# A change to a kernel

A Trainium2 kernel in Tile. Each change is traced through the code before it is run; then its result is given, and at the end why.

## The inputs

From the reference program:

~~~python
D_MODEL = 1024
BATCH = 1
SEQ = 256
DEPTH = 2
HEAD_DIM = 64
D_MIX = D_MODEL
GROUP_W = D_MIX // 4
N_HEADS_A = GROUP_W // HEAD_DIM
N_HEADS_B = GROUP_W // HEAD_DIM
N_GROUPS_C = 4
N_GROUPS_D = 4
MOBA_BLOCK = 256
MOBA_TOPK = 3
QBLOCK = 128
ROPE_THETA = 500000.0
ROPE_DIM = HEAD_DIM // 4
SGU_CHUNK = 128
POOL_WINDOWS = (2, 4, 8, 16)
D_FF = 2816
CONV_WIDTH = 3
DN_ALPHA = (2 * DEPTH) ** 0.25
DN_BETA = (8 * DEPTH) ** -0.25
LN_EPS = 1e-5
IN_SIZES = (GROUP_W, GROUP_W, GROUP_W, GROUP_W, GROUP_W, GROUP_W, N_HEADS_B, GROUP_W, GROUP_W, GROUP_W)
IN_SPLITS = tuple(int(s) for s in np.cumsum(IN_SIZES)[:-1])
N_IN = int(sum(IN_SIZES))
CHUNK = 64
DN_HEADS = 8
DN_DK = 128
DN_DV = 128
DN_WIDTH = DN_HEADS * DN_DK
CONV_K = 4
SA_HEADS = 8
SA_HD = 128
SA_WIDTH = SA_HEADS * SA_HD
IDX_HEADS = 8
IDX_HD = 64
TOPK_MAX = 256
Q_BLOCK = 128
XA_HEADS = 4
XA_HD = 256
XA_WIDTH = XA_HEADS * XA_HD
N_MEM = 256
ROPE_DIV = 4
D_FF_2 = ((8 * D_MODEL // 3 + 255) // 256) * 256
def setup_inputs(seed=0):
    out = dict(first_inputs(seed))
    for name, value in second_inputs(seed + 1).items():
        if name != "x":
            out[name + "_2"] = value
    return out
def setup_inputs(seed=0):
    import zlib
    import numpy as np
    out = dict(_drawn_inputs(seed))
    spreads = {}
    factors = {'b_forget': 33.104,
     'sgu_ln_g': 3.576,
     'sgu_ln_b': 5.495,
     'norm_mem_2': 8.0,
     'dn_norm_2': 14.483,
     'norm_final_2': 8.074,
     'norm_ffn_2': 5.857}
    for name, (base, spread) in spreads.items():
        noise = np.random.default_rng([zlib.crc32(name.encode()), seed]).standard_normal(out[name].shape)
        drawn = base * np.exp(spread * noise) if base else spread * noise
        out[name] = __import__('jax').numpy.asarray(drawn.astype(out[name].dtype))
    for name, factor in factors.items():
        out[name] = (out[name] * factor).astype(out[name].dtype)
    return out
~~~

## The kernel

This version passes the check below. Parts that the changes do not touch are left out, as marked.

~~~python
import math
from collections import deque
from contextlib import ExitStack
import numpy as np
import concourse.bass as bass
import concourse.tile as tile
from concourse import mybir
from concourse._compat import with_exitstack
F32 = mybir.dt.float32
F32R = mybir.dt.float32r
I32 = mybir.dt.int32
AF = mybir.ActivationFunctionType
# ... lines 13 to 17 left out
D = 1024
S = 256
KT = 8
DFF = 2816
# ... lines 22 to 24 left out
DQ, DK, DV, DZ, DB, DA = 0, 1024, 2048, 3072, 4096, 4104
SQ, SK, SV, IQ, IK, IW, XQ, GL = 4112, 5136, 6160, 7184, 7696, 7760, 7768, 8792
def _host_consts():
    f = np.float32
    i = np.arange(128)
    ident = np.eye(128, dtype=f)
# ... lines 31 to 69 left out
class Fut:
    def __init__(self):
        self.at = None
        self.val = None
# ... lines 74 to 80 left out
class Order:
# ... lines 82 to 93 left out
    def spawn(self, gen, prio=1):
        def go():
            self.seq += 1
            self.procs.append(Proc(gen, prio, self.seq))
        self.later(go)
# ... lines 99 to 105 left out
    def set(self, f, val=True, extra=0.0):
        p = self.cur
        def go():
            f.at, f.val = max(p.last, self.now) + self.LAT + extra, val
        self.later(go)
    def give(self, name, n=1, extra=0.0):
        p = self.cur
        def go():
            self.tok[name].extend([max(p.last, self.now) + self.LAT + extra] * n)
        self.later(go)
# ... lines 116 to 157 left out
    def run(self):
        while self.procs:
# ... lines 160 to 204 left out
            end = s + cost
# ... lines 206 to 216 left out
class Eng:
    def __init__(self, o, eng, kind):
        self._o, self._e, self._k = o, eng, kind
    def __getattr__(self, name):
        f = getattr(self._e, name)
        o, kind = self._o, self._k
        def call(out, *a, rkeys=None, wkeys=None, **k):
            ins = [x for x in list(a) + [v for q, v in k.items() if q != "accum_out"] if hasattr(x, "tensor")]
            n = _size(out)
            if name in ("tensor_reduce", "bn_stats", "max"):
                n = _size(ins[0])
            ps = out.tensor.name in o.psum or any(x.tensor.name in o.psum for x in ins)
            reads = rkeys if rkeys is not None else [x.tensor.name for x in ins]
            writes = wkeys if wkeys is not None else [out.tensor.name]
            if k.get("accum_out") is not None:
                writes = writes + [k["accum_out"].tensor.name]
            if kind == "V":
                rate = 1.92e3 if name in ("tensor_copy", "tensor_scalar") and not ps else 0.96e3
                o.op("dve", 0.069 + n / rate * (8 if name == "reciprocal" else 1), reads, writes, lambda: f(out, *a, **k))
            else:
                base = (0.052 if ps else 0.094) + n / 1.2e3
                tb = TABLES.get(a[1]) if name == "activation" else None
                def cost():
                    if tb and tb != o.table:
                        o.table = tb
                        return base + 1.28
                    return base
                o.op("act", cost, reads, writes, lambda: f(out, *a, **k))
        return call
class Ten:
# ... lines 247 to 256 left out
    def transpose(self, out, in_, ident):
        self._o.op("pe", 0.109, [in_.tensor.name], [out.tensor.name], lambda: self._e.transpose(out, in_, ident))
@with_exitstack
def stack_kernel(ctx: ExitStack, tc: tile.TileContext, A: dict, out: bass.AP, dbg=None):
    nc = tc.nc
    o = Order()
    V, SC, PE, GP = Eng(o, nc.vector, "V"), Eng(o, nc.scalar, "S"), Ten(o, nc.tensor), nc.gpsimd
    def pool(name, bufs, **k):
        return ctx.enter_context(tc.tile_pool(name=name, bufs=bufs, **k))
    const = pool("const", 1)
    wraw = pool("wraw", NRAW)
    wsp = pool("wsp", NHL)
# ... lines 269 to 274 stand in the diff
        if dbg is not None and name in dbg:
            store(dbg[name][:, t], ap)
    def bank():
        t_ = ps.tile([128, 512], F32, tag="ps", name="ps")
        o.psum.add(t_.tensor.name)
        return t_
    o.new_bank = bank
    o.tok = {"ps": [0.0] * 8, "s2": [0.0] * NS, "raw": [0.0] * NRAW, "hl": [0.0] * NHL}
    ONE = ("ps", 1)
    def slot(shape, name, dt=F32):
        return s2.tile(shape, dt, tag="s2", name=name)
    def S2(n):
        return ("s2", n)
    def r32(ap):
        return ap.bitcast(F32)
    def load(eng, dst, src, us=3.0):
        key = dst.tensor.name
        def go():
            eng.dma_start(dst, src)
            o.ready[key] = max(o.ready.get(key, 0.0), o.now + us)
        o.later(go)
    def store(dst, src):
        o.later(lambda: nc.sync.dma_start(dst, src))
    ident = const.tile([128, 128], F32, name="ident")
    load(nc.sync, ident, A["c_id"])
    xres = [const.tile([128, D], F32, name=f"xres{t}") for t in range(2)]
    load(nc.sync, xres[0], A["x"][0, 0:128, :], 4.0)
# ... lines 302 to 304 left out
    lm = const.tile([128, 7, 128], I32, name="lm")
# ... lines 306 to 308 left out
    def pack(name, ap, per):
        n = 1
        for d in ap.shape:
            n *= d
        flat = bass.AP(tensor=ap.tensor, offset=ap.offset, ap=[[128, n // 128], [1, 128]])
        for i in range(n // 128 // per):
            pcols[f"{name}{i}"] = row[0] + i * per
        spans.append((row[0], flat))
        row[0] += n // 128
    pack("pscale", A["pool_scale"], 2)
# ... lines 319 to 324 stand in the diff
    pack("c4", A["conv_w_2"], 24)
    pack("bg", A["b_gate_2"], 8)
    nslot = -(-row[0] // 128)
    pcol = const.tile([128, nslot, 128], F32, name="pcol")
    pcolf = pcol.rearrange("p a b -> p (a b)")
    def pc(name, i, n=1):
        a = pcols[name] + i
        return pcolf[:, a:a + n]
    def bcast(ap1, n, offset=0):
        return bass.AP(tensor=ap1.tensor, offset=ap1.offset + offset, ap=[[0, 128], [1, n]])
    def small_bc(name, ap1, n):
        t_ = const.tile([128, n], F32, name=name)
        load(GP, t_, bcast(ap1, n))
        return t_
# ... lines 339 to 341 left out
    bforg = small_bc("bforg", A["b_forget"], 8)
    def params():
        n = -(-nslot // 4)
        yield S2(n)
        prow = [slot([128, 4, 128], "prow") for _ in range(n)]
        V.memset(prow[-1], 0.0)
        for r0, ap2 in spans:
            m, done = ap2.shape[0], 0
            while done < m:
                s_, p_ = divmod(r0 + done, 128)
                k = min(m - done, 128 - p_)
                load(GP, prow[s_ // 4][p_:p_ + k, s_ % 4, :], ap2[done:done + k, :], 8.0)
                done += k
        for i in range(n):
            yield [prow[i]]
            k = min(4, nslot - 4 * i)
            p = yield ONE
            p = p.rearrange("p (a b) -> p a b", b=128)
            for j in range(k):
                PE.transpose(p[:, j, :], prow[i][:, j, :], ident)
# ... lines 362 to 364 left out
        o.give("s2", n)
    alog = small_bc("alog", A["a_log_2"], 16)
    dtb = small_bc("dtb", A["dt_bias_2"], 16)
    dnn = small_bc("dnn", A["dn_norm_2"], 256)
    load(GP, lm, A["c_lm"], 20.0)
    def rsqrt(y, v, n):
        t_ = small.tile([128, n], F32, tag=f"rs{n}", name="rs")
        V.tensor_scalar(t_.bitcast(I32), v.bitcast(I32), 1, None, op0=ALU.logical_shift_right)
        V.tensor_scalar(y.bitcast(I32), t_.bitcast(I32), -1.0, float(0x5F3759DF), op0=ALU.mult, op1=ALU.add)
        for _ in range(3):
# ... lines 375 to 380 stand in the diff
        d = small.tile([128, n], F32, tag=f"lp_d{n}", name="lp_d")
        m = small.tile([128, n], F32, tag=f"lp_m{n}", name="lp_m")
        SC.activation(a, x_, AF.Abs)
        SC.activation(a, a, AF.Exp, scale=-1.0)
        yield [a]
        V.tensor_scalar(u, a, 1.0, None, op0=ALU.add)
        V.tensor_scalar(d, u, -1.0, None, op0=ALU.add)
        V.tensor_scalar(m, d, 0.0, None, op0=ALU.is_equal)
        V.tensor_tensor(d, d, m, op=ALU.add)
# ... lines 390 to 392 left out
        V.tensor_tensor(u, u, a, op=ALU.mult)
        V.tensor_tensor(u, u, d, op=ALU.mult)
        V.tensor_tensor(m, m, a, op=ALU.mult)
        V.tensor_tensor(dst, u, m, op=ALU.add)
    def split(hi, lo, src):
        SC.copy(hi, src)
        V.tensor_tensor(lo, src, r32(hi), op=ALU.subtract)
    stream = []
    weights = []
    class W:
        def __init__(self, parts, kt, n):
            self.parts, self.kt, self.n = parts, kt, n
            self.raw, self.got = Fut(), Fut()
            weights.append(self)
    def wcols(ap, n=256):
        return W([(ap, 0, n)], KT, n)
    def wrows(ap):
        return W([(ap, 0, D)], 2, D)
    def loader():
        for i, w in enumerate(weights):
            yield ("raw", 1)
            if i == 1:
                load(nc.sync, xres[1], A["x"][0, 128:256, :], 8.0)
            if i == 2:
                load(nc.sync, cst, A["c_f32"], 13.0)
            w.t_raw = wraw.tile([128, w.kt, w.n], F32, tag="raw", name="raw")
# ... lines 419 to 422 left out
    class Split:
        def __init__(self):
            self.at = {"hi": 0, "lo": 0}
        def prio(self, which):
            return lambda: -0.5 if self.at[which] <= state["used"] + 1 else 0.7
        def run(self, which):
            for i, w in enumerate(weights):
                self.at[which] = i
                if which == "hi":
                    yield w.raw
                    yield ("hl", 1)
                    w.hi = wsp.tile([128, w.kt, w.n], F32R, tag="hi", name="whi")
                    w.lo = wsp.tile([128, w.kt, w.n], F32R, tag="lo", name="wlo")
                    w.name = w.hi.tensor.name
# ... lines 437 to 453 left out
    def sub(pair, k, ts=slice(None)):
        hi, lo = pair
        return hi[k // 2][:, k % 2, ts], lo[k // 2][:, k % 2, ts]
    def prod3(p, ah, al, bh, bl, first, last):
        PE.matmul(p, ah, bh, start=first, stop=False, dep=False)
        PE.matmul(p, ah, bl, start=False, stop=False, dep=False)
        PE.matmul(p, al, bh, start=False, stop=last, dep=False)
    class X:
        def __init__(self):
            self.f = [Fut(), Fut()]
            self.pair = None
        def new(self, name):
            self.pair = ([slot([128, 2, S], name + "h", F32R) for _ in range(4)],
                         [slot([128, 2, S], name + "l", F32R) for _ in range(4)])
            return self
    def upto(w, k):
        def f():
            t_ = 0.0
            for k0, key in getattr(w, "cuts", [(0, "")]):
                if k0 < k:
                    if key not in o.ready:
                        return None
                    t_ = max(t_, o.ready[key])
# ... lines 477 to 483 left out
    def run_fm(w, x, cb, m=256):
        p = yield ONE
        q = p.rearrange("p (f t) -> p f t", f=2)
        yield x.f
        using(w)
        for f in range(max(1, m // 128)):
            mm_ = min(128, m)
            for k0 in range(0, KT, 4):
                yield upto(w, k0 + 4)
                for k in range(k0, k0 + 4):
                    c = slice(f * 128, f * 128 + mm_)
                    xh, xl = sub(x.pair, k)
                    prod3(q[:mm_, f, :], w.hi[:, k, c], w.lo[:, k, c], xh, xl, k == 0, k == KT - 1)
        o.give("hl", 1)
        o.spawn(cb(q), 0)
# ... lines 499 to 504 left out
    def run_tm(ws, x, cbs):
        ps_ = []
        for w in ws:
            p = yield ONE
            ps_.append(p.rearrange("p (t n) -> p t n", t=2))
        for t in range(2):
            yield x.f[t]
            for w, p, cb in zip(ws, ps_, cbs):
                using(w)
                yield from half_tm(p[:, t, :], t, w, x)
                if t == 1:
                    o.give("hl", 1)
                    o.spawn(cb(p), 0)
    def run_tm_wide(w, x, cb):
        ps_ = []
        using(w)
        for t in range(2):
            p = yield ONE
            yield x.f[t]
            yield from half_tm(p[:, :w.n], t, w, x)
            ps_.append(p)
        o.give("hl", 1)
        o.spawn(cb(ps_), 0)
    class KAcc:
        def __init__(self, n):
            self.n, self.i, self.acc = n, 0, None
            self.f = [Fut(), Fut()]
    def run_k(ks, chunks):
        if ks.acc is None:
            b = yield ("ps", 4)
            ks.acc = [b[:2], b[2:]]
        base = ks.i
        ks.i += len(chunks)
        for t in range(2):
            for j, (w, hf) in enumerate(chunks):
                hi, lo = yield hf
                using(w)
                for k in range(2):
                    yield upto(w, k + 1)
                    a, b = hi[:, k, t * 128:t * 128 + 128], lo[:, k, t * 128:t * 128 + 128]
                    first, last = base + j == 0 and k == 0, base + j == ks.n - 1 and k == 1
                    for ph in range(3):
                        for h in range(2):
                            c = slice(h * 512, h * 512 + 512)
                            PE.matmul(ks.acc[t][h], b if ph == 2 else a, (w.lo if ph == 1 else w.hi)[:, k, c],
                                      start=first and ph == 0, stop=last and ph == 2, dep=False)
                if t == 1:
                    o.give("hl", 1)
                    o.give("s2", 2)
            if base + len(chunks) == ks.n:
                o.set(ks.f[t])
    def add(gen):
        stream.append(gen)
    def run_stream():
        for g in stream:
            yield from g
    def call(fn):
        fn()
        return
        yield
    def turn(src):
        yield [src]
        p = yield ONE
        p = p.rearrange("p (f t) -> p f t", f=2)
        for f in range(2):
            for t in range(2):
# ... lines 571 to 598 stand in the diff
        s1 = small.tile([128, 1], F32, tag="ss1", name="ss1")
        rs = small.tile([128, 1], F32, tag="rstd", name="rstd")
        for h in range(2):
# ... lines 602 to 618 stand in the diff
                load(nc.sync, mt[h], A["mem_2"][0, t * 128:t * 128 + 128, h * 512:h * 512 + 512], 6.0)
            yield mt
            xn = [slot([128, 512], "xn") for _ in range(2)]
            yield from rms_scale(xn, mt)
            for q in range(2):
                yield [xn[q]]
                p = yield ONE
                p = p.rearrange("p (k t) -> p k t", k=4)
                for k in range(4):
                    PE.transpose(p[:, k, :], xn[q][:, k * 128:k * 128 + 128], ident)
                yield [p]
# ... lines 630 to 652 stand in the diff
            if not filler:
                return
            l, u = filler.pop(0)
            def put(p, l=l, u=u):
                yield S2(1)
                yield [p]
                st = slot([128, 2, 256], "mst")
                SC.copy(st, p)
# ... lines 661 to 672 stand in the diff
        pi = small.tile([128, 2], I32, tag="posi", name="posi", bufs=1)
        for t in range(2):
            load(GP, pi[:, t:t + 1], A["positions_2"][0, t * 128:t * 128 + 128].rearrange("(p o) -> p o", o=1))
        pf = small.tile([128, 2], F32, tag="posf", name="posf", bufs=1)
        ang = small.tile([128, 2, 24], F32, tag="ang", name="ang", bufs=1)
        n_ = small.tile([128, 2, 24], F32, tag="angn", name="angn", bufs=1)
# ... lines 679 to 685 left out
        def parts(x_, k):
            o_, left = [], x_
            for _ in range(k):
                e = math.floor(math.log2(left))
                q = 2.0 ** (e - 5)
                c_ = math.floor(left / q) * q
                o_.append(c_)
                left -= c_
            return o_
        TWO_PI = 2 * math.pi
        for step, k in ((TWO_PI * 4096, 8), (TWO_PI, 8)):
            V.tensor_scalar(n_, ang, float(np.float32(1.0 / step)), magic, op0=ALU.mult, op1=ALU.add)
# ... lines 698 to 700 left out
        pif = float(np.float32(math.pi))
        V.tensor_scalar(n_, ang, pif, None, op0=ALU.is_gt)
        V.scalar_tensor_tensor(ang, n_, -TWO_PI, ang, op0=ALU.mult, op1=ALU.add)
        V.tensor_scalar(n_, ang, -pif, None, op0=ALU.is_lt)
        V.scalar_tensor_tensor(ang, n_, TWO_PI, ang, op0=ALU.mult, op1=ALU.add)
        yield [ang]
        SC.activation(sn, ang, AF.Sin)
        SC.activation(hs, ang, AF.Sin, scale=0.5)
        yield [hs]
        V.tensor_tensor(hs, hs, hs, op=ALU.mult)
# ... lines 711 to 717 left out
    def rope(x_, tab, nh, half):
# ... lines 719 to 721 left out
        def tb(lo, hi):
            return tab[:, :, None, lo:hi].to_broadcast([128, 2, nh, hi - lo])
# ... lines 724 to 727 left out
    def acq(n):
        yield S2(n)
    def hold(f, own=True):
        def cb(p):
            if own:
                yield S2(1)
            yield [p]
            t_ = slot([128, 2, 256], "hold")
            SC.copy(t_, p)
            o.give("ps")
            o.set(f, t_)
        return cb
    def roped(f, tab, nh, half, own=True):
        def cb(p):
            yield S2(2 if own else 1)
            yield [p]
            s_ = slot([128, 2, 256], "rp")
            SC.copy(s_, p)
            o.give("ps")
            yield [s_]
            rope(s_.rearrange("p t (h d) -> p t h d", h=nh), tab, nh, half)
            p2 = yield from turn(s_)
            t_ = slot([128, 2, S], "rpT")
            SC.copy(t_, p2)
            o.give("ps")
            o.give("s2", 1)
            o.set(f, t_)
        return cb
    def attn2(scores, addm, scale, v_of, put):
        Pt = [slot([128, 2, 128], "P0"), slot([128, 2, 256], "P1")]
        for t in range(2):
# ... lines 759 to 762 left out
            p = yield ONE
# ... lines 764 to 767 left out
            V.scalar_tensor_tensor(P_, p, scale, addm(t), op0=ALU.mult, op1=ALU.add)
# ... lines 769 to 771 left out
            for i in range(2):
                SC.activation(P_[:, i, :], P_[:, i, :], AF.Exp, bias=nm[:, i:i + 1], accum_out=sm[:, i:i + 1])
# ... lines 774 to 777 left out
        for i in range(2):
            yield [Pt[1]]
            p = yield ONE
            PE.transpose(p[:, 0:128], Pt[0][:, i, :], ident)
            PE.transpose(p[:, 128:256], Pt[1][:, i, 0:128], ident)
            PE.transpose(p[:, 256:384], Pt[1][:, i, 128:256], ident)
            yield [p]
            pT = slot([128, 384], "pT")
            SC.copy(pT, p[:, 0:384])
            o.give("ps")
            yield [pT]
# ... lines 789 to 798 stand in the diff
                gb.append(t_)
        if x is not None:
# ... lines 801 to 807 stand in the diff
            for h in range(2):
                V.scalar_tensor_tensor(s_[h], xres[t][:, h * 512:h * 512 + 512], ALPHA, ks.acc[t][h], op0=ALU.mult, op1=ALU.add)
                V.bn_stats(st[:, h, :], s_[h])
# ... lines 811 to 838 stand in the diff
            for h in range(2):
                c = slice(h * 512, h * 512 + 512)
                V.tensor_tensor(xres[t][:, c], xres[t][:, c], ks.acc[t][h], op=ALU.add)
            o.give("ps", 2)
            o.set(f[t])
            show(name, t, xres[t])
    def first_block(l, xT, x_next):
        win = A["w_in"][l]
        pw = small.tile([128, 2, 64], F32, tag="pw", name="pw", bufs=2)
        spill = small.tile([128, 4, 16], F32, tag="spill", name="spill", bufs=1)
        yT = [Fut() for _ in range(4)]
        def new_y():
            return slot([128, 2, S], "yh", F32R), slot([128, 2, S], "yl", F32R)
        def small_attn(fq, fk, fv, addm, q, nfree):
# ... lines 853 to 855 left out
            yield S2(2)
            y = new_y()
            for par in range(2):
                add_ = (yield from addm(par)) if addm else None
                yield S2(4)
                b = yield ONE
# ... lines 862 to 865 left out
                def put(i):
                    return yp[r, i, :]
                    yield
                def am(t):
# ... lines 870 to 872 left out
                    return m[:, None, :].to_broadcast([128, 2, 128 * (t + 1)])
                yield from attn2(scores, am, 0.125, lambda k, i: v_[:, k, (2 * i + par) * 64:(2 * i + par) * 64 + 64], put)
                yield [yp]
                split(y[0][r], y[1][r], yp[r])
                o.give("ps")
                o.give("s2", 4 + (2 if addm else 0))
            o.give("s2", nfree)
            o.set(yT[q], y)
        fb = [Fut() for _ in range(3)]
        gates = {}
        def b_v(ps_):
            yield S2(1)
            yield ps_
            vb = slot([128, 2, 260], "vb")
            for t in range(2):
                SC.copy(vb[:, t, :], ps_[t][:, :260])
            o.give("ps", 2)
            o.set(fb[2], vb)
# ... lines 891 to 896 left out
            yield from log1pexp(lp, flf, 8)
# ... lines 898 to 988 left out
        def c_u(p):
# ... lines 990 to 1001 left out
            for g in range(4):
                V.scalar_tensor_tensor(gu[:, :, g * 64:g * 64 + 64], pm[:, g], pc(f"sgub{l}", g), gu[:, :, g * 64:g * 64 + 64],
                                       op0=ALU.add, op1=ALU.mult)
            o.give("ps")
            p2 = yield from turn(gu)
            y = new_y()
            split(y[0], y[1], p2)
            o.give("ps")
            o.give("s2", 3)
            o.set(yT[2], y)
        f_band = Fut()
        def bands():
            yield S2(2)
            band = slot([128, 4, 128], "band")
            load(GP, band, A["c_band"][0:128])
            band1 = slot([128, 4, 128], "band1")
            load(GP, band1, A["c_band"][128:256])
            load(GP, spill, A["c_spill"])
            load(GP, pw, A["pool_w"][l].rearrange("(a b) c d -> (b c) a d", b=2))
            o.set(f_band, (band, band1))
        def d_p(p):
            yield S2(4)
            yield [p]
            dp = slot([128, 2, 256], "dp")
            SC.copy(dp, p)
# ... lines 1027 to 1029 left out
            b = yield ONE
            pp = b.rearrange("p (f t) -> p f t", f=2)
            for g in range(4):
                q = pp[(g % 2) * 64:(g % 2) * 64 + 64, g // 2, :]
# ... lines 1034 to 1037 left out
            yield [pp]
            pld = slot([128, 2, 256], "pld")
            SC.copy(pld, pp)
            o.give("ps")
            yield [pld]
            b = yield ONE
            pp = b.rearrange("p (f t) -> p f t", f=2)
            for g in range(4):
                r = slice((g % 2) * 64, (g % 2) * 64 + 64)
                PE.matmul(pp[r, g // 2, :], pw[r, g // 2, :], pld[r, g // 2, :], start=True, stop=True)
            yield [pp]
            V.tensor_tensor(pld, pp, pc(f"pscale{l}", 0, 2)[:, :, None].to_broadcast([128, 2, 256]), op=ALU.mult)
            o.give("ps")
            y = new_y()
            split(y[0], y[1], pld)
            o.give("s2", 4)
            o.set(yT[3], y)
        add(call(lambda: (o.spawn(sgu_w(), 4), o.spawn(bands(), 4))))
        if l == 0:
            add(call(lambda: (o.spawn(params(), 4), o.spawn(mem_norm(), 5))))
        add(run_tm([wcols(win[:, 1796:2052])], xT, [c_v]))
        add(run_tm([wcols(win[:, 1540:1796])], xT, [c_u]))
        add(run_tm([wcols(win[:, 2052:2308])], xT, [d_p]))
# ... lines 1061 to 1066 stand in the diff
        ch = [(wrows(wo[c * 256:c * 256 + 256, :]), yT[c]) for c in (0, 1, 2, 3)]
        add(run_k(ks1, ch[0:1]))
# ... lines 1069 to 1076 stand in the diff
        hs = [Fut() for _ in range(11)]
# ... lines 1078 to 1085 stand in the diff
                    SC.activation(c_[:, f, :], p[:, f, :], AF.Identity, bias=pc(f"cb{l}", ft), scale=pc(f"cw{3 * l + 2}", ft))
                    for j, sh in ((1, 1), (0, 2)):
                        V.scalar_tensor_tensor(c_[:, f, sh:], p[:, f, :S - sh], pc(f"cw{3 * l + j}", ft), c_[:, f, sh:],
                                               op0=ALU.mult, op1=ALU.add)
                o.give("ps")
                cvs[i, s_] = c_
                if s_ == 0:
                    yield [c_]
                    SC.activation(c_, c_, AF.Silu)
                    return
                yield S2(2)
                g = cvs[i, 0]
                V.tensor_tensor(g, g, c_, op=ALU.mult)
                h = slot([128, 2, S], "hh", F32R), slot([128, 2, S], "hl", F32R)
                split(h[0], h[1], g)
                o.give("s2", 2)
                o.set(hs[i], h)
            return cb
# ... lines 1104 to 1119 stand in the diff
        add(call(lambda: o.spawn(norm_in(f_in, f"nmix{l}", hT), 0)))
        nt = small.tile([128, 2, 88], F32, tag="nt", name="nt", bufs=1)
        beta = small.tile([128, 2, 8], F32, tag="beta", name="beta", bufs=1)
        ga = small.tile([128, 2, 8], F32, tag="ga", name="ga", bufs=1)
        gc = small.tile([128, 2, 8], F32, tag="gc", name="gc", bufs=1)
        egl = small.tile([128, 8], F32, tag="egl", name="egl", bufs=1)
        eg1 = small.tile([128, 8], F32, tag="eg1", name="eg1", bufs=1)
        f_nt, f_g, f_z = Fut(), Fut(), Fut()
        def narrow(p):
            yield S2(1)
            yield [p]
            nf = slot([128, S], "nf")
            SC.copy(nf[:88, :], p[:88, 0, :])
            o.give("ps")
            yield [nf]
            p = yield ONE
            for t in range(2):
                PE.transpose(p[:, t * 88:t * 88 + 88], nf[:88, t * 128:t * 128 + 128], ident[:88, :88])
# ... lines 1138 to 1140 left out
            o.give("s2", 1)
            o.set(f_nt)
# ... lines 1143 to 1148 left out
            yield from log1pexp(lp, gaf, 16)
# ... lines 1150 to 1156 left out
            p = yield ONE
# ... lines 1158 to 1162 left out
            V.tensor_tensor(egl, p[:, 16:24], gc[:, 0, :], op=ALU.subtract)
# ... lines 1164 to 1167 left out
            o.set(f_g)
        fiq = [Fut(), Fut()]
        f_mask = Fut()
        def index():
            yield f_nt
            iw = small.tile([128, 2, 8], F32, tag="iw", name="iw", bufs=1)
            V.tensor_scalar(iw, nt[:, :, 80:88], float(8 ** -0.5 * 64 ** -0.5), None, op0=ALU.mult)
            ik = small.tile([128, 2, 2, 64], F32, tag="ik", name="ik", bufs=1)
            ikT = small.tile([128, S], F32, tag="ikT", name="ikT", bufs=1)
# ... lines 1177 to 1224 left out
        odT.pair = ([None] * 4, [None] * 4)
# ... lines 1226 to 1247 left out
        def delta(g, fk, fq, fv, fz):
            ts = [slice(0, 128), slice(128, 256)]
# ... lines 1250 to 1455 left out
        def delta_units(g):
            fk, fq, fv, fz = Fut(), Fut(), Fut(), Fut()
            dst, vdst, gate_z, proc, vals = delta(g, fk, fq, fv, fz)
            for base, d, f in ((DK, dst(0), fk), (DQ, dst(1), fq), (DV, vdst, fv)):
                c0 = base + g * 256
# ... lines 1461 to 1463 left out
            c0 = DZ + g * 256
            add(run_tm([wcols(win[:, c0:c0 + 256])], hT, [gate_z]))
        osX = X()
        osX.pair = ([None] * 4, [None] * 4)
        f_os = [Fut() for _ in range(4)]
        def sel(g, fk, fq, fv):
# ... lines 1470 to 1477 left out
            def put(i):
# ... lines 1479 to 1491 left out
        def sel_units(g):
            fk, fq, fv = Fut(), Fut(), Fut()
            for base, f in ((SK, fk), (SQ, fq)):
                c0 = base + g * 256
                add(run_tm([wcols(win[:, c0:c0 + 256])], hT, [roped(f, rope2[:, :, 0:64], 2, 16, False)]))
            c0 = SV + g * 256
# ... lines 1498 to 1500 left out
        oxX.pair = ([None] * 4, [None] * 4)
        f_ox = [Fut() for _ in range(4)]
        def mematt(h, fq):
            mk = slot([128, 2, S], "mk")
            mv = slot([128, 2, 256], "mv")
# ... lines 1506 to 1546 left out
        def branch(i, ox, fs, first, f_m=None):
            for u in range(4):
                fg = Fut()
                def gate(p, u=u, fg=fg):
                    yield S2(1)
                    yield [p]
                    gt = slot([128, 2, S], "gt")
                    for f in range(2):
                        SC.activation(gt[:, f, :], p[:, f, :], AF.Sigmoid, bias=pc(f"bg{3 * l + i}", 2 * u + f))
                    o.give("ps")
                    o.set(fg, gt)
                def merge(p, u=u, fg=fg):
                    gt = yield fg
                    if first:
                        yield S2(1)
                        mg[u] = slot([128, 2, S], "mg")
# ... lines 1563 to 1569 left out
                    o.give("s2", 1)
                    if f_m:
                        yield S2(2)
                        m_ = slot([128, 2, S], "mh", F32R), slot([128, 2, S], "ml", F32R)
                        split(m_[0], m_[1], mg[u])
                        o.give("s2", 1)
                        o.set(f_m[u], m_)
                c0 = GL + i * D + u * 256
                add(run_fm(wcols(win[:, c0:c0 + 256]), hT, gate))
                ox.f = fs
                add(run_fm(wcols(A["w_branch_2"][l, i, :, u * 256:u * 256 + 256]), ox, merge))
                if f_m and u >= 1:
                    if u < 3:
                        add(run_k(ks, [(wrows(A["w_out_2"][l, (u - 1) * 256:u * 256, :]), f_m[u - 1])]))
            add(call(lambda: o.give("s2", 8)))
        wi = [wcols(win[:, IQ + u * 256:IQ + u * 256 + 256]) for u in range(2)]
        add(acq(8))
        add(run_tm(wi, hT, [roped(fiq[u], rope2[:, :, 64:96], 4, 8, False) for u in range(2)]))
        wn = W([(win[:, DB:DB + 16], 0, 16), (win[:, IK:IK + 72], 16, 72)], KT, 88)
        add(run_fm(wn, hT, narrow, 88))
        add(call(lambda: o.spawn(index(), 0.8)))
        plan = PLAN
        for kind, g in plan:
# ... lines 1593 to 1595 left out
            elif kind == "s":
                add(acq(9))
                sel_units(g)
            else:
                add(acq(6))
                fq = Fut()
                c0 = XQ + g * 256
                add(run_fm(wcols(win[:, c0:c0 + 256]), hT, hold(fq, False)))
                add(call(lambda g=g, fq=fq: o.spawn(mematt(g, fq), 0.6)))
        ks = KAcc(4)
        f_m = [Fut() for _ in range(4)]
        branch(1, osX, f_os, True)
# ... lines 1608 to 1619 stand in the diff
        acts = {}
        def act_g(i):
            def cb(p):
                yield S2(1)
                yield [p]
                c_ = slot([128, 2, S], "cv")
# ... lines 1626 to 1629 left out
        def act_u(i):
            def cb(p):
                yield S2(2)
# ... lines 1633 to 1636 left out
                src = c_
                if i == 0:
                    src = yield from turn(c_)
                h = slot([128, 2, S], "hh", F32R), slot([128, 2, S], "hl", F32R)
                split(h[0], h[1], src)
                if i == 0:
                    o.give("ps")
                o.give("s2", 1)
                o.set(hs[i], h)
            return cb
        def down(*ii):
            add(run_k(ks2, [(wrows(wfo[i * 256:i * 256 + 256, :]), hs[i]) for i in ii]))
        for i in range(11):
            wg = wcols(wfi[:, i * 256:i * 256 + 256])
            wu = wcols(wfi[:, DFF + i * 256:DFF + i * 256 + 256])
            if i == 0:
                add(run_tm([wg, wu], hT2, [act_g(i), act_u(i)]))
            else:
                add(run_fm(wg, hT2, act_g(i)))
                add(run_fm(wu, hT2, act_u(i)))
# ... lines 1657 to 1664 stand in the diff
        xT0.new("xT")
        yield [ident]
        for t in range(2):
            yield xres[t:t + 1]
            yield from to_fm(xT0, halves(t), t)
    def finish(f):
        yield S2(6)
        nf_t = [slot([128, 512], "nfin") for _ in range(2)]
        for h in range(2):
            load(GP, nf_t[h], bcast(A["norm_final_2"], 512, h * 512))
        for t in range(2):
            yield f[t]
            xn = [slot([128, 512], "xn") for _ in range(2)]
            yield from rms_scale(xn, halves(t))
            for h in range(2):
                V.tensor_tensor(xn[h], xn[h], nf_t[h], op=ALU.mult)
                store(out[0, t * 128:t * 128 + 128, h * 512:h * 512 + 512], xn[h])
# ... lines 1682 to 1688 stand in the diff
    o.spawn(start(), -1)
    sp_ = Split()
    o.spawn(sp_.run("hi"), sp_.prio("hi"))
    o.spawn(sp_.run("lo"), sp_.prio("lo"))
    o.spawn(run_stream(), 9)
# ... lines 1694 to 1700 stand in the diff
        'w_in_2', 'b_gate_2', 'conv_w_2', 'a_log_2', 'dt_bias_2', 'dn_norm_2', 'w_mem_kv_2', 'w_branch_2', 'w_out_2',
        'norm_ffn_2', 'w_ffn_in_2', 'w_ffn_out_2', 'norm_final_2']
_OUTS = [((1, 256, 1024), 'float32')]
def kernel(**inputs):
    import concourse.bacc as _bacc
    from concourse.bass_utils import run_bass_kernel_spmd as _run
# ... lines 1707 to 1709 left out
    given.update(_host_consts())
# ... lines 1711 to 1720 left out
~~~

## The check

Each version is built for the chip and then run in the instruction-level simulator with its race detector on. The run must end, and the outputs must be finite and agree with the reference within bounds. A version can fail by a data race, a semaphore race, a deadlock, NaN or inf, wrong values, a read of memory that it has not written, or a refusal by the build. The simulator fills memory that was never written with NaN and refuses most reads of bytes that still belong to an earlier tile. Tile gives a tile its slot at its first write; tiles of one tag take their slots in the order in which the code first writes them, while other ready work may be reordered; a deadlock over slots is found when the kernel is built. The race detector takes semaphore waits and drains, with what follows from them, as order. Queue order serves between TensorE's matmuls and transposes, except in the row-tile case below; on another engine it does not order a compute instruction's write after an earlier compute instruction's read, whatever the distance. It also counts as data races, when nothing orders them, two engines on one PSUM bank and 32-partition quadrant, reads included; two matmuls from different row tiles of one tiling mode into one bank and quadrant; and two Pool instructions in which different Q7 cores both read or both write the same 16 partitions, the cores being counted from each operand's start partition. A wait on an engine's compute instruction covers its earlier compute instructions. Most reads of SBUF or PSUM bytes last written under another tensor's name are refused, padding included.

## Change 1, to the kernel above

~~~diff
--- before.py
+++ after.py
@@ -269,6 +269,7 @@
     ps = pool("ps", 8, space=PSUM)
     dram = pool("dram", 1, space=DRAM)
     s2 = pool("s2", NS)
+    fm_tmp = pool("fm_tmp", 1)
     small = pool("small", 2)
     ctx.enter_context(tc.manual_schedule())
     def show(name, t, ap):
@@ -319,6 +320,8 @@
     pack("sgub", A["sgu_b"], 4)
     pack("cw", A["conv_w"], 44)
     pack("cb", A["conv_b"], 44)
+    for n in ("ln1_g", "ln1_b", "ln2_g", "ln2_b"):
+        pack(n, A[n], 8)
     pack("nmem", A["norm_mem_2"], 8)
     pack("nmix", A["norm_mix_2"], 8)
     pack("nffn", A["norm_ffn_2"], 8)
@@ -375,6 +378,17 @@
             V.tensor_tensor(t_, y, y, op=ALU.mult)
             V.scalar_tensor_tensor(t_, t_, -0.5, v, op0=ALU.mult, op1=ALU.mult)
             V.scalar_tensor_tensor(y, t_, 1.5, y, op0=ALU.add, op1=ALU.mult)
+    def rsqrt1(y, v, scale, eps):
+        vs = small.tile([128, 4], F32, tag="rsv", name="rsv")
+        t_ = small.tile([128, 1], F32, tag="rs1", name="rs")
+        V.tensor_scalar(vs[:, 0:1], v, scale, eps, op0=ALU.mult, op1=ALU.add)
+        V.tensor_scalar(t_.bitcast(I32), vs[:, 0:1].bitcast(I32), 1, None, op0=ALU.logical_shift_right)
+        for i, c in enumerate((64.0, 16.0, 4.0)):
+            V.tensor_scalar(vs[:, i + 1:i + 2], vs[:, 0:1], c, None, op0=ALU.mult)
+        V.tensor_scalar(y.bitcast(I32), t_.bitcast(I32), -1.0, float(0x5F3759DF - 3 * 2 ** 23 - 2 ** 31), op0=ALU.mult, op1=ALU.add)
+        for i in range(3):
+            V.scalar_tensor_tensor(t_, y, vs[:, i + 1:i + 2], y, op0=ALU.mult, op1=ALU.mult)
+            V.scalar_tensor_tensor(y, t_, -3.0, y, op0=ALU.add, op1=ALU.mult)
     def log1pexp(dst, x_, n):
         a = small.tile([128, n], F32, tag=f"lp_a{n}", name="lp_a")
         u = small.tile([128, n], F32, tag=f"lp_u{n}", name="lp_u")
@@ -571,28 +585,36 @@
                 PE.transpose(p[:, f, t * 128:t * 128 + 128], src[:, t, f * 128:f * 128 + 128], ident)
         yield [p]
         return p
-    def to_fm(x, xn, t, gain=None):
+    def to_fm(x, xn, t, gain=None, bias=None):
         hi, lo = x.pair
         ts = slice(t * 128, t * 128 + 128)
-        fs = []
-        for q in range(4):
+        for q in range(0, 4, 2):
             yield [xn[q // 2]]
-            if q % 2 == 0:
-                p = yield ONE
-                p = p.rearrange("p (k t) -> p k t", k=4)
-            for k in range(2):
-                c = ((2 * q + k) % 4) * 128
-                PE.transpose(p[:, 2 * (q % 2) + k, :], xn[q // 2][:, c:c + 128], ident)
-            if q % 2:
-                yield [p]
-                for i in range(2):
-                    qq, pp = q - 1 + i, p[:, 2 * i:2 * i + 2, :]
-                    if gain is not None:
-                        f = small.tile([128, 2, 128], F32, tag="gain", name="f")
-                        V.tensor_tensor(f, pp, gain[:, 2 * qq:2 * qq + 2, None].to_broadcast([128, 2, 128]), op=ALU.mult)
-                        pp = f
-                    split(hi[qq][:, :, ts], lo[qq][:, :, ts], pp)
-                o.give("ps")
+            p = yield ONE
+            p = p.rearrange("p (k t) -> p k t", k=4)
+            for k in range(4):
+                PE.transpose(p[:, k, :], xn[q // 2][:, k * 128:k * 128 + 128], ident)
+            yield [p]
+            src = p
+            if gain is not None:
+                src = fm_tmp.tile([128, 4, 128], F32, tag="fm", name="fm")
+                for k in range(4):
+                    g, b = gain[:, 2 * q + k:2 * q + k + 1], 0.0 if bias is None else bias[:, 2 * q + k:2 * q + k + 1]
+                    if k % 2 == 0:
+                        if bias is None:
+                            SC.activation(src[:, k, :], p[:, k, :], AF.Copy, scale=g)
+                        else:
+                            SC.activation(src[:, k, :], p[:, k, :], AF.Identity, scale=g, bias=b)
+                    elif bias is None:
+                        V.tensor_scalar(src[:, k, :], p[:, k, :], g, None, op0=ALU.mult)
+                    else:
+                        V.tensor_scalar(src[:, k, :], p[:, k, :], g, b, op0=ALU.mult, op1=ALU.add)
+                yield [src]
+            for i in range(2):
+                SC.copy(hi[q + i][:, :, ts], src[:, 2 * i:2 * i + 2, :])
+            for i in range(2):
+                V.tensor_tensor(lo[q + i][:, :, ts], src[:, 2 * i:2 * i + 2, :], r32(hi[q + i][:, :, ts]), op=ALU.subtract)
+            o.give("ps")
         o.set(x.f[t])
     def rms_scale(dst, src):
         ss = small.tile([128, 2], F32, tag="ss", name="ss")
@@ -602,17 +624,17 @@
             SC.activation(dst[h], src[h], AF.Square, accum_out=ss[:, h:h + 1])
         yield [ss]
         V.tensor_tensor(s1, ss[:, 0:1], ss[:, 1:2], op=ALU.add)
-        V.tensor_scalar(s1, s1, 1.0 / D, 1e-6, op0=ALU.mult, op1=ALU.add)
-        rsqrt(rs, s1, 1)
+        rsqrt1(rs, s1, 1.0 / D, 1e-6)
+        yield [rs]
         SC.activation(dst[0], src[0], AF.Copy, scale=rs)
         V.tensor_scalar(dst[1], src[1], rs, None, op0=ALU.mult)
     def halves(t):
         return [xres[t][:, h * 512:h * 512 + 512] for h in range(2)]
-    mnT = []
+    mnT_d = [dram.tile([128, 2, S], F32, name=f"mnT{q}") for q in range(4)]
     f_mnT = Fut()
     def mem_norm():
         yield S2(8)
-        mnT.extend(slot([128, 2, S], "mnT") for _ in range(4))
+        mnT = [slot([128, 2, S], "mnT") for _ in range(4)]
         for t in range(2):
             mt = [slot([128, 512], "mt") for _ in range(2)]
             for h in range(2):
@@ -630,23 +652,34 @@
                 for i in range(2):
                     V.tensor_copy(mnT[2 * q + i][:, :, t * 128:t * 128 + 128], p[:, 2 * i:2 * i + 2, :])
                 o.give("ps")
-        o.give("s2", 4)
-        o.set(f_mnT)
-    memx = [X(), X()]
-    def mem_x(l):
+        yield mnT
+        for q in range(4):
+            store(mnT_d[q], mnT[q])
+        o.give("s2", 8, 3.0)
+        o.set(f_mnT, True, 3.0)
+    def mem_x(l, x):
         yield f_mnT
         yield [pcol]
-        yield S2(9)
-        memx[l].new("memx")
+        yield S2(12)
+        x.new("memx")
+        f = [slot([128, 2, S], "f") for _ in range(4)]
         for q in range(4):
-            f = slot([128, 2, S], "f")
-            V.tensor_tensor(f, mnT[q], pc(f"nmem{l}", 2 * q, 2)[:, :, None].to_broadcast([128, 2, S]), op=ALU.mult)
-            split(memx[l].pair[0][q], memx[l].pair[1][q], f)
-        o.give("s2", 1)
+            load(nc.sync, f[q], mnT_d[q], 4.0)
+        for q in range(4):
+            yield [f[q]]
+            V.tensor_tensor(f[q], f[q], pc(f"nmem{l}", 2 * q, 2)[:, :, None].to_broadcast([128, 2, S]), op=ALU.mult)
+            split(x.pair[0][q], x.pair[1][q], f[q])
+            o.give("s2", 1)
         for t in range(2):
-            o.set(memx[l].f[t])
-        if l == 1:
-            o.give("s2", 4)
+            o.set(x.f[t])
+    mx = {"l": None}
+    def prep(l):
+        x = X()
+        mx.update(l=l, x=x)
+        add(call(lambda: o.spawn(mem_x(l, x), 3)))
+    def drop():
+        mx["l"] = None
+        add(call(lambda: o.give("s2", 8)))
     mkv_d = [[dram.tile([128, 2, 2, 256], F32, name=f"mkv{l}{h}") for h in range(4)] for l in range(L)]
     def fill(n):
         for _ in range(n):
@@ -661,12 +694,12 @@
                 o.give("ps")
                 store(mkv_d[l][u % 4][:, u // 4], st)
                 o.give("s2", 1, 2.0)
-                if u == 7:
-                    o.give("s2", 8)
+            if l != mx["l"]:
+                prep(l)
             w = wcols(A["w_mem_kv_2"][l, :, u * 256:u * 256 + 256])
-            if u == 0:
-                add(call(lambda l=l: o.spawn(mem_x(l), 3)))
-            add(run_fm(w, memx[l], put) if u < 4 else run_tm([w], memx[l], [put]))
+            add(run_fm(w, mx["x"], put) if u < 4 else run_tm([w], mx["x"], [put]))
+            if u == 7:
+                drop()
     filler = [(l, u) for l in range(L) for u in range(8)]
     rope2 = const.tile([128, 2, 96], F32, name="rope2")
     def rope_tables():
@@ -789,10 +822,10 @@
             q = yield from put(i)
             PE.matmul(q, v_of(0, i), pT[:, 0:256], start=True, stop=False)
             PE.matmul(q[:, 128:256], v_of(1, i), pT[:, 256:384], start=False, stop=True)
-    def layer_norm(ks, g_ap, b_ap, x, name):
+    def layer_norm(ks, g, b, l, x, name):
         yield S2(8)
         gb = []
-        for ap in (g_ap, b_ap):
+        for ap in (A[g][l], A[b][l]):
             for h in range(2):
                 t_ = slot([128, 512], "lngb")
                 load(GP, t_, bcast(ap, 512, h * 512))
@@ -801,7 +834,8 @@
             yield ks.f[0]
             yield S2(8)
             x.new("xT")
-        for t in range(2):
+        left = [0, 1]
+        def part(t):
             yield ks.f[t]
             s_ = [slot([128, 512], "xs") for _ in range(2)]
             st = small.tile([128, 2, 6], F32, tag="bst", name="bst")
@@ -811,28 +845,47 @@
             o.give("ps", 2)
             mv = small.tile([128, 2], F32, tag="mv", name="mv")
             V.bn_aggr(mv, st)
-            V.tensor_scalar(mv[:, 1:2], mv[:, 1:2], 1e-5, None, op0=ALU.add)
             rs = small.tile([128, 1], F32, tag="rstd", name="rstd")
-            rsqrt(rs, mv[:, 1:2], 1)
+            rsqrt1(rs, mv[:, 1:2], 1.0, 1e-5)
+            if x is None:
+                for h in range(2):
+                    V.scalar_tensor_tensor(s_[h], s_[h], mv[:, 0:1], gb[h], op0=ALU.subtract, op1=ALU.mult)
+                    V.scalar_tensor_tensor(halves(t)[h], s_[h], rs, gb[2 + h], op0=ALU.mult, op1=ALU.add)
+                end(t)
+                return
+            nb = small.tile([128, 1], F32, tag="nb", name="nb")
+            V.scalar_tensor_tensor(nb, mv[:, 0:1], -1.0, rs, op0=ALU.mult, op1=ALU.mult)
+            yield [nb]
+            SC.activation(s_[0], s_[0], AF.Identity, scale=rs, bias=nb)
+            V.tensor_scalar(s_[1], s_[1], mv[:, 0:1], rs, op0=ALU.subtract, op1=ALU.mult)
+            o.spawn(keep(t, s_), 3)
+            yield from to_fm(x, s_, t, pc(f"{g}{l}", 0, 8), pc(f"{b}{l}", 0, 8))
+        def keep(t, s_):
+            yield x.f[t]
             for h in range(2):
-                V.scalar_tensor_tensor(s_[h], s_[h], mv[:, 0:1], gb[h], op0=ALU.subtract, op1=ALU.mult)
-                V.scalar_tensor_tensor(halves(t)[h], s_[h], rs, gb[2 + h], op0=ALU.mult, op1=ALU.add)
+                V.tensor_tensor(s_[h], s_[h], gb[h], op=ALU.mult)
+                V.tensor_tensor(halves(t)[h], s_[h], gb[2 + h], op=ALU.add)
+            end(t)
+        def end(t):
             show(name, t, xres[t])
-            if x is not None:
-                yield from to_fm(x, halves(t), t)
-        o.give("s2", 8)
-        o.set(f_x[name])
+            o.set(f_x[name][t])
+            left.remove(t)
+            o.give("s2", 2 if left else 6)
+        for t in range(2):
+            o.spawn(part(t), 0)
     f_x = {}
     def norm_in(fprev, gain, x):
         yield fprev[0]
         yield S2(12)
         x.new("hT")
-        for t in range(2):
+        def part(t):
             yield fprev[t]
             xn = [slot([128, 512], "xn") for _ in range(2)]
             yield from rms_scale(xn, halves(t))
             yield from to_fm(x, xn, t, pc(gain, 0, 8))
-        o.give("s2", 4)
+            o.give("s2", 2)
+        for t in range(2):
+            o.spawn(part(t), 0)
     def residual(ks, f, name):
         for t in range(2):
             yield ks.f[t]
@@ -1061,6 +1114,8 @@
         add(call(lambda: o.give("s2", 8)))
         if l == 0:
             add(call(lambda: o.spawn(rope_tables(), 4)))
+        if l == 0:
+            prep(0)
         fill(F_ATT)
         ks1 = KAcc(4)
         wo = A["w_o"][l]
@@ -1069,8 +1124,8 @@
         add(run_k(ks1, ch[1:2]))
         add(run_k(ks1, ch[2:4]))
         xT2 = X()
-        f_x[f"b1_ln1_{l}"] = Fut()
-        add(call(lambda: o.spawn(layer_norm(ks1, A["ln1_g"][l], A["ln1_b"][l], xT2, f"b1_ln1_{l}"), 0)))
+        f_x[f"b1_ln1_{l}"] = [Fut(), Fut()]
+        add(call(lambda: o.spawn(layer_norm(ks1, "ln1_g", "ln1_b", l, xT2, f"b1_ln1_{l}"), 0)))
         fill(F_LN1)
         wup, wdn = A["w_up"][l], A["w_down"][l]
         ks2 = KAcc(11)
@@ -1078,8 +1133,14 @@
         cvs = {}
         def conv3(i, s_):
             def cb(p):
-                yield S2(1)
+                yield S2(1 if i else 2)
                 yield [p]
+                if i == 0:
+                    ct = slot([128, 2, S], "ct")
+                    SC.copy(ct, p)
+                    o.give("ps")
+                    p = yield from turn(ct)
+                    o.give("s2", 1)
                 c_ = slot([128, 2, S], "cv")
                 for f in range(2):
                     ft = s_ * 22 + 2 * i + f
@@ -1104,16 +1165,19 @@
         def down(*ii):
             add(run_k(ks2, [(wrows(wdn[i * 256:i * 256 + 256, :]), hs[i]) for i in ii]))
         for i in range(11):
-            for s_ in range(2):
-                c0 = s_ * DFF + i * 256
-                add(run_fm(wcols(wup[:, c0:c0 + 256]), xT2, conv3(i, s_)))
+            wgu = [wcols(wup[:, c0:c0 + 256]) for c0 in (i * 256, DFF + i * 256)]
+            if i == 0:
+                add(run_tm(wgu, xT2, [conv3(i, 0), conv3(i, 1)]))
+            else:
+                for s_ in range(2):
+                    add(run_fm(wgu[s_], xT2, conv3(i, s_)))
             if i >= 2:
                 down(i - 2)
         add(call(lambda: o.give("s2", 8)))
         down(9, 10)
-        f_x[f"b1_{l}"] = Fut()
-        add(call(lambda: o.spawn(layer_norm(ks2, A["ln2_g"][l], A["ln2_b"][l], x_next, f"b1_{l}"), 0)))
-        fill(F_LN2 if l == 0 else 16)
+        f_x[f"b1_{l}"] = [Fut(), Fut()]
+        add(call(lambda: o.spawn(layer_norm(ks2, "ln2_g", "ln2_b", l, x_next, f"b1_{l}"), 0)))
+        fill(F_LN2[l])
     def second_block(l, f_in, f_out):
         hT = X()
         win = A["w_in_2"][l]
@@ -1608,12 +1672,17 @@
         branch(2, oxX, f_ox, False)
         branch(0, odT, f_od, False, f_m)
         add(call(lambda: o.give("s2", 8)))
+        if l == 0:
+            prep(1)
         wo = A["w_out_2"][l]
         add(run_k(ks, [(wrows(wo[u * 256:u * 256 + 256, :]), f_m[u]) for u in (2, 3)]))
         f_mid = [Fut(), Fut()]
         add(call(lambda: o.spawn(residual(ks, f_mid, f"b2_mix_{l}"), 0)))
         hT2 = X()
         add(call(lambda: o.spawn(norm_in(f_mid, f"nffn{l}", hT2), 0)))
+        if l == 0:
+            fill(F_B2[0])
+            drop()
         wfi, wfo = A["w_ffn_in_2"][l], A["w_ffn_out_2"][l]
         ks2 = KAcc(11)
         hs = [Fut() for _ in range(11)]
@@ -1657,8 +1726,12 @@
             if i >= 2:
                 down(i - 2)
         add(call(lambda: o.give("s2", 8)))
+        if l == 0:
+            prep(1)
         down(9, 10)
         add(call(lambda: o.spawn(residual(ks2, f_out, f"b2_{l}"), 0)))
+        if l == 0:
+            fill(16)
     xT0, xT1 = X(), X()
     def start():
         yield S2(8)
@@ -1682,7 +1755,9 @@
     f_mid, f_end = [Fut(), Fut()], [Fut(), Fut()]
     first_block(0, xT0, xT1)
     first_block(1, xT1, None)
-    second_block(0, [f_x["b1_1"]] * 2, f_mid)
+    if mx["l"] == 1:
+        drop()
+    second_block(0, f_x["b1_1"], f_mid)
     second_block(1, f_mid, f_end)
     add(call(lambda: o.spawn(finish(f_end), 0)))
     o.spawn(loader(), -2)
@@ -1694,7 +1769,7 @@
     o.run()
     if dbg is not None:
         print("modelled", o.now, {k: len(v) for k, v in o.tok.items()})
-F_ATT, F_LN1, F_LN2 = 2, 3, 3
+F_ATT, F_LN1, F_LN2, F_B2 = 2, 1, (1, 3), (3, 3)
 PLAN = [("d", 0), ("s", 0), ("d", 1), ("s", 1), ("x", 0), ("d", 2), ("s", 2), ("x", 1), ("d", 3), ("s", 3), ("x", 2), ("x", 3)]
 _INS = ['x', 'w_in', 'b_forget', 'sgu_ln_g', 'sgu_ln_b', 'sgu_w', 'sgu_b', 'pool_w', 'pool_scale', 'w_o', 'ln1_g', 'ln1_b',
         'w_up', 'conv_w', 'conv_b', 'w_down', 'ln2_g', 'ln2_b', 'mem_2', 'positions_2', 'norm_mix_2', 'norm_mem_2',
~~~

### Trace

**Step 1, the hunks in order.**
- Pools: `fm_tmp = pool("fm_tmp", 1)`, one slot per tag.
- `pack`: four LayerNorm vectors, groups of 8 columns.
- `rsqrt1`: a scaled Newton iteration, tags `rsv` [128,4] and `rs1` [128,1].
- `to_fm`: one bank per `q` in 0, 2; gain and bias go through an `fm` tile written by ACT and DVE, then `yield [src]`, then hi/lo.
- `rms_scale`: uses `rsqrt1` and adds `yield [rs]`.
- `mem_norm`/`mem_x`: `mnT` goes through DRAM tiles; `prep`/`drop` handle the s2 tokens.
- `layer_norm`: `part(t)` is spawned twice, plus `keep` and `end`; `f_x` becomes pairs.
- `norm_in`: `part(t)` is spawned twice.
- `conv3`: pair 0 goes through `run_tm` and `turn`.
- `second_block`: added `prep(1)`, `fill` and `drop`; new F constants.

**Step 2, pack.** `ln1_g` is [2,1024], so `n // 128` is 16, and per = 8 gives `ln1_g0` and `ln1_g1`. `pc(f"{g}{l}", 0, 8)` reads eight columns. These match. `nslot` comes from `row[0]`, so the tiles grow with it.

**Step 3, does rsqrt1 converge to the positive root?** Take v = 1. `vs[0]>>1` is 532676608. The constant is 1597463007 − 25165824 − 2147483648 = −575186465. Their combination is −1107863073, inside int32, and its bit pattern is the negative of about 0.1208, i.e. −z/8 with z ≈ 0.966.
- Trip 0, c = 64: t = v·z², y = (t − 3)(−z/8) = z1/4.
- Trip 1, c = 16: t = v·z1², y = −z2/2.
- Trip 2, c = 4: y = z3, positive.

`vs[:, i + 1:i + 2]` holds 64v, 16v and 4v in that order. The fp32 rounding of the integer only disturbs the low bits of the seed. The arithmetic holds.

**Step 4, to_fm indices.** For q = 0 the transposes take columns 0 to 511 of `xn[0]`, and the gains are columns 0..3. For q = 2 they take `xn[1]` and gains 4..7. `hi[q + i]` receives `src[:, 2i:2i+2]`, so hi[0], hi[1], hi[2] and hi[3] are all covered. ACT and DVE both read bank `p`; the trackers order two engines within one tensor, so no collision follows. A [P,1] scale and bias are legal pointer operands on both engines.

**Step 5, memory branch.** `mem_norm` takes 8: four `mnT` and the four `mt`/`xn` tiles. It gives all 8 back after `store(mnT_d[q], mnT[q])`. `mem_x` takes 12, returns one per q (4), and leaves 8 for `drop`. Prep and drop by units:
- `prep(0)`, then in block 1 l = 0: 2+1+1 = 4 units.
- l = 1: 2+1+3 = 6 units, so unit (0,7) drops and (1,0) preps 1.
- `if mx["l"] == 1: drop()`.
- Block 2: `prep(1)`, three units, `drop()`, `prep(1)`, then the last three, with u == 7 dropping.

The tokens balance. DRAM tiles are written before they are loaded, since `f_mnT` gates the load, and they are tracked tiles.

**Step 6, layer_norm tokens.** 8 for `gb` and `s_`: `end` gives 2 first and 6 last. `keep` waits on `x.f[t]`, so `s_` is overwritten only after the transposes are issued. The `f_x` pairs are read as lists by `norm_in(f_in...)`, and `second_block(0, f_x["b1_1"], f_mid)` passes a pair. This is consistent.

**Step 7, conv3 pair 0.** `S2(2)`: `ct` and `c_`, with `ct` given back after `turn`. The `run_tm` callback receives [token, t, column], `turn` transposes it to feature-major, and `o.give("ps")` later frees the second bank. The counts agree.

**Step 8, can two tiles of tag `fm` be live at once?** The pool has one slot. Inside one `to_fm` the q = 0 tile's readers are issued before the q = 2 tile is created. Across the two spawned parts nothing orders them: no token such as `("fm", 1)` exists in `o.tok`, and `yield [src]` hands control back between the writes and the reads of `src`. Suppose part 0 has issued its `fm` writes and rests at `yield [src]`, and part 1's bank becomes ready. Part 1 then issues `SC.activation(src[:, k, :], ...)` into a second `fm` tile. That write must wait for the release of part 0's tile, which needs part 0's `SC.copy(hi...)`. That copy stands later in the same ACT queue, whose order `tc.manual_schedule()` keeps as written. The result is a cycle.

**Step 9, do the parts really overlap?** In `layer_norm` and in the mid-block `norm_in`, the starts are staggered by `ks.f`. The last `run_k` of two chunks does 24 matmuls of N = 512, about 5.2 us, for t = 1. A part lasts some 6 to 8 us, so overlap there is marginal.

It is different for the `norm_in` that opens a second block. Before `add(call(lambda: o.spawn(norm_in(f_in, ...), 0)))` the stream runs `fill(F_LN2[1])`, three units of 96 matmuls at about 0.11 us each, roughly 30 us. Both `f_x["b1_1"]` futures are probably set by then, so part 0 and part 1 are both runnable from the same moment. The last `fill(16)` has three units left as well, ahead of block 2's l = 1.

**Step 10, the interleaving by time.** Costs come from `Eng`.
- ACT: Squares of part 0 until 1.04, of part 1 until 2.08.
- DVE: sum and `rsqrt1` are 13 small ops, about 0.9: part 0 until about 2.0, part 1 until about 3.3.
- Part 0's scaled half is ready near 2.7 and its q = 0 bank near 3.3. Its DVE drains queue behind part 1's `rsqrt1`, so `src` is ready near 3.8.
- Its hi copies take 0.6 on ACT and the lo subtractions 0.67 on DVE, until about 5.0. The generator issues the q = 2 transposes when the last lo subtraction has started, bank ready near 5.2. ACT's two drains and DVE's two follow, so `src` is ready later still.
- Part 1's first bank is ready near 4.7, inside the interval between part 0's q = 0 and q = 2 `SC.copy` calls, with ACT free about 4.8.

So part 1's `fm` writes go onto ACT ahead of part 0's q = 2 `SC.copy`. Exact times depend on LAT and on the selection rule in lines 160 to 204, which are left out. With two parts making two trips each, and at least two such openings, avoiding every such interval looks unlikely.

**Step 11, other small tags.** `ss`, `ss1`, `rstd`, `rsv`, `mv` and `nb` have two buffers for two parts. A third user at the same time would need `mem_norm`, which is spawned early. No fault follows.

**Step 12, weighing.** Arithmetic, indices and tokens hold. The fault that stands is the single `fm` slot shared by two concurrent generators that yield between write and read. It makes a slot cycle through ACT's in-order queue, to be reported at build time. The doubt lies in the unseen selection rule. The forecast is a deadlock.

Verdict before the run: it deadlocks (chance of passing: 30 in 100).

### Result

The version deadlocked.

~~~text
DeadlockException: Deadlock detected!
Tile raw_1945 (needed by I-1946, InstDMACopy from kernel.py::434) is waiting for a slot of tag 'raw' (without tag= or offset=, a tile's tag is its name) of pool 'wraw' (bufs=3); all of that tag's slots are held by raw_1640, raw_1721, raw_1737.
Tile fm_1775 (needed by I-1776, InstActivation from kernel.py::244) is waiting for a slot of tag 'fm' (without tag= or offset=, a tile's tag is its name) of pool 'fm_tmp' (bufs=1); all of that tag's slots are held by fm_1763.
If the tiles on a line above must be live at the same time, raise bufs= for their tag or give some of them another tag.
  line 1792, in kernel: with tile.TileContext(nc) as tc:
~~~

## Trying a fix

Step 8 found this fault: `fm_1763` holds the one slot of `fm_tmp` (bufs=1) while `fm_1775` waits; `raw_1945` likely stalls downstream. A repair must issue one trip's readers before the next trip's first write. A token does so without more SBUF.

~~~diff
--- before.py
+++ after.py
@@ -281,5 +281,5 @@
         return t_
     o.new_bank = bank
-    o.tok = {"ps": [0.0] * 8, "s2": [0.0] * NS, "raw": [0.0] * NRAW, "hl": [0.0] * NHL}
+    o.tok = {"ps": [0.0] * 8, "s2": [0.0] * NS, "raw": [0.0] * NRAW, "hl": [0.0] * NHL, "fm": [0.0]}
     ONE = ("ps", 1)
     def slot(shape, name, dt=F32):
@@ -598,4 +598,5 @@
             src = p
             if gain is not None:
+                yield ("fm", 1)
                 src = fm_tmp.tile([128, 4, 128], F32, tag="fm", name="fm")
                 for k in range(4):
@@ -615,4 +616,6 @@
             for i in range(2):
                 V.tensor_tensor(lo[q + i][:, :, ts], src[:, 2 * i:2 * i + 2, :], r32(hi[q + i][:, :, ts]), op=ALU.subtract)
+            if gain is not None:
+                o.give("fm")
             o.give("ps")
         o.set(x.f[t])
~~~

The token is taken before the first write of `fm` and given after the last lo subtraction is issued, so every later `fm` write follows all readers of the tile before it. A holder waits only on `src`, whose writes are already issued, so no token cycle arises. No SBUF is added. The risks are that the left-out part of `Order` treats token names specially, and a second fault hidden by this one; both look small. Chance of passing: 84 in 100.

The patched version passed the check.

The pass confirms the shared slot as the fault and the token as its cure; with no `fm` stall left, no `raw` stall showed. The patched version was not run on a chip. Given up is the overlap of two parts between the first `fm` write and the last lo subtraction. "Must" in the try is too strict: that order is needed only between trips that share a slot. That `Order` takes a new token name rested on left-out lines.

## Why change 1 failed

A later tile's first write must not be issued ahead of the earlier tile's readers on the same in-order queue when it needs that tile's slot. The rule comes from the code: one buffer, `tc.manual_schedule()`, under which each engine issues its instructions in the order written, and here a yield between write and read. Before the change, `to_fm` wrote its `gain` tile and read it in `split` from a pool with two buffers, and `norm_in` ran both values of `t` in one generator, so no other generator used that tag in between.

On a chip. The build stops while the instructions are being ordered, so no program exists and nothing reaches a chip.

The trace in hindsight. The forecast was right, by the right mechanism; step 8 decided it. The place was likely wrong.

Step 9 is false in "three units of 96 matmuls": `run_fm` issues 2 × 8 × 3 = 48, and two of those three units are `run_fm`. It also leans on the second block's opening. Block 1's two feed-forward parts alone issue 2 × (22 × 48 + 11 × 24) = 2640 matmuls before it, taking each weight of the `run_tm` pair as 48, while the stuck ids are 1763 and 1775. The overlap is likely in the first `layer_norm`, which step 9 called "marginal".

Step 10's timeline is for that later place and rests on left-out scheduling lines. The runs bear out that parts overlap: ordering their use of the slot was enough for the patched version to pass.

To carry over. When a change splits a loop into concurrently spawned generators, check each tile tag they share: if one generator's write of a new tile can be issued between another's write and read of its tile, ahead of that read on the same in-order queue, the tag needs a slot for each generator that can be between the two at once, or a token taken before the first write and held until the last reader is issued.
